# A change to a kernel

A Trainium2 kernel in raw Bass. Each change is traced through the code before it is run; then its result is given, and at the end why.

## The inputs

From the reference program:

~~~python
D_MODEL = 1024
BATCH = 1
SEQ = 512
DEPTH = 1
MOBA_HEADS = 8
MOBA_HEAD_DIM = 64
MOBA_BLOCK = 256
MOBA_TOPK = 3
MOBA_Q_CHUNK = 32
GLA_HEADS = 4
GLA_DK = D_MODEL // 2 // GLA_HEADS
GLA_DV = D_MODEL // GLA_HEADS
GLA_GATE_RANK = 16
GLA_GATE_TAU = 16.0
GLA_CHUNK = 64
T5_BUCKETS = 32
T5_MAX_DIST = 128
D_FF = 4 * D_MODEL
EPS = 1e-6
MOBA_WIDTH = MOBA_HEADS * MOBA_HEAD_DIM
GLA_K_WIDTH = GLA_HEADS * GLA_DK
GLA_V_WIDTH = GLA_HEADS * GLA_DV
IN_SPLIT_SIZES = (MOBA_WIDTH, MOBA_WIDTH, MOBA_WIDTH,
                  GLA_K_WIDTH, GLA_K_WIDTH, GLA_V_WIDTH, GLA_GATE_RANK, GLA_V_WIDTH,
                  D_MODEL, D_MODEL)
IN_SPLIT_POINTS = tuple(sum(IN_SPLIT_SIZES[:i + 1]) for i in range(len(IN_SPLIT_SIZES) - 1))
D_IN = sum(IN_SPLIT_SIZES)
DEPTH_2 = 2
FOX_HEADS = 8
FOX_HEAD_DIM = 64
FOX_WIDTH = FOX_HEADS * FOX_HEAD_DIM
RET_HEADS = 4
RET_HEAD_DIM = 128
RET_WIDTH = RET_HEADS * RET_HEAD_DIM
MIX_WIDTH = FOX_WIDTH + RET_WIDTH
D_FF_2 = 4 * D_MODEL
def setup_inputs(seed=0):
    out = dict(first_inputs(seed))
    for name, value in second_inputs(seed + 1).items():
        if name != "x":
            out[name + "_2"] = value
    return out
def setup_inputs(seed=0):
    import zlib
    import numpy as np
    out = dict(_drawn_inputs(seed))
    spreads = {}
    factors = {'moba_q_norm_g': 8.0,
     'moba_k_norm_g': 8.0,
     'gla_gate_bias': 3.581,
     'gla_out_norm_g': 3.25,
     'ret_gn_g_2': 8.0}
    for name, (base, spread) in spreads.items():
        noise = np.random.default_rng([zlib.crc32(name.encode()), seed]).standard_normal(out[name].shape)
        drawn = base * np.exp(spread * noise) if base else spread * noise
        out[name] = jnp.asarray(drawn.astype(out[name].dtype))
    for name, factor in factors.items():
        out[name] = (out[name] * factor).astype(out[name].dtype)
    return out
~~~

## The kernel

This version passes the check below. Parts that the changes do not touch are left out, as marked.

~~~python
from contextlib import ExitStack
import numpy as np
import concourse.bass as bass
from concourse import mybir
F32 = mybir.dt.float32
F32R = mybir.dt.float32r
U32 = mybir.dt.uint32
ALU = mybir.AluOpType
ACT = mybir.ActivationFunctionType
AX = mybir.AxisListType
KB = 1024
S = 512
# ... lines 13 to 17 left out
WHOLE = slice(0, S)
# ... lines 19 to 48 left out
        self.handle, self.n, self.at = handle, 0, {}
    def up(self, *key, by=1):
        self.n += by
        if Signal.counting:
            assert key not in self.at, key
            self.at[key] = self.n
        assert self.at[key] == self.n, key
        return self.handle, by
    def mark(self, key):
        if Signal.counting:
            self.at[key] = self.n
        assert self.at[key] == self.n, key
    def __getitem__(self, key):
        key = key if isinstance(key, tuple) else (key,)
        return self, (self.at.get(key, 0) if Signal.counting else self.at[key])
class Waits:
    def __init__(self, e):
        self.e, self.past = e, {}
    def wait_ge(self, *events):
        most = {}
        for signal, value in events:
            if value > max(self.past.get(signal, 0), most.get(signal, 0)):
                most[signal] = value
        for signal, value in most.items():
            self.past[signal] = value
            self.e.wait_ge(signal.handle, value)
class Counting:
    def same(self, *args, **kw):
        return self
    matmul = transpose = activation = tensor_tensor = scalar_tensor_tensor = tensor_scalar = same
    tensor_copy = memset = copy_predicated = tensor_tensor_scan = tensor_tensor_reduce = same
# ... lines 80 to 86 stand in the diff
        self.cols(w_in, 1536, 1792)
        self.pair(w_in, 2)
        self.cols(w_in, 1792, 2176)
        self.pair(w_in, 3)
        self.cols(w_in, 2176, 2560)
        self.values(w_in, 2560, 3584)
        self.cols(w_in, 3584, 3600)
        self.cols(w_in, 3600, 4624)
        self.cols(w_in, 4624, 5648)
        self.cols(w_in, 5648, 6672)
        for c in (0, 512):
            self.slab(w_bm, 0, 4, c, c + 512, "B")
        self.gates = len(self.slabs)
        self.cols(w_bg, 0, 1024)
        self.cols(w_out, 0, 1024)
# ... lines 102 to 108 stand in the diff
            self.pair(w_in2[L], 1 - L)
            self.cols(w_in2[L], 1536, 1544)
            self.values(w_in2[L], 1024, 1536)
            self.cols(w_in2[L], 1544, 1672)
            self.pair(w_in2[L], 2)
            self.cols(w_in2[L], 1672, 1928)
            self.pair(w_in2[L], 3)
            self.values(w_in2[L], 2568, 3080)
            self.cols(w_in2[L], 1928, 2568)
            self.cols(w_in2[L], 3080, 3592)
            self.cols(w_out2[L], 0, 1024)
# ... lines 120 to 125 stand in the diff
        nk, ncol = k1 - k0, c1 - c0
        cuts = {"T": [(0, nk, j, min(j + 128, ncol)) for j in range(0, ncol, 128)],
                "V": [(j, j + 2, 0, ncol) for j in range(0, nk, 2)],
                "B": [(0, nk, j, j + 256) for j in range(0, ncol, 256)]}[kind]
        self.pieces += [(len(self.slabs), 0, c) for c in cuts]
        self.slabs.append([(v, nk, ncol, 0)])
    def pair(self, src, j):
        v = src.rearrange("(k p) c -> p k c", p=128)
        self.pieces += [(len(self.slabs), part, (0, 8, 0, 128)) for part in range(2)]
        self.slabs.append([(v[:, :, c:c + 128], 8, 128, o) for o, c in ((0, 128 * j), (1024, 512 + 128 * j))])
    def cols(self, src, c0, c1, k0=0, k1=8):
        for c in range(c0, c1, 256):
            self.slab(src, k0, k1, c, min(c + 256, c1), "T")
    def values(self, src, c0, c1):
        for c in range(c0, c1, 512):
            for k in (0, 4):
                self.slab(src, k, k + 4, c, c + 512, "V")
    def fours(self, src, c0, c1):
        v = src.rearrange("(k p) c -> p k c", p=128)
        for c in range(c0, c1, 256):
            n = len(self.slabs)
            self.sums |= {len(self.pieces) + 1, len(self.pieces) + 2}
            self.pieces += [(n, 0, cut) for cut in ((0, 8, 0, 128), (0, 8, 0, 128), (0, 8, 0, 128), (4, 8, 128, 256))]
            self.slabs.append([(v[:, :, c:c + 256], 8, 256, 0)])
    def width(self, i):
        return self.pieces[i][2][3] - self.pieces[i][2][2]
    def tiles(self, i, stage, wh, wl, u):
        n, part, (k0, k1, c0, c1) = self.pieces[i]
        _, nk, ncol, o = self.slabs[n][part]
        src = stage[n % 2][:, o:o + nk * ncol].rearrange("p (k c) -> p k c", k=nk)[:, k0:k1, c0:c1]
        m, size = c1 - c0, (k1 - k0) * (c1 - c0)
# ... lines 157 to 161 left out
class Walk:
    def __init__(self, weights, own, high=nothing, low=nothing, sums=nothing):
        self.weights, self.own = weights, own
        self.high, self.low, self.sums = high, low, sums
        self.quads, self.rest = 0, []
        self.ring, self.slot, self.freed = [0, 1, 2, 3], {}, [None] * 7
# ... lines 168 to 176 left out
    def widen(self, *key):
        self.mark(*key)
        for u in (4, 5, 6):
            self.freed[u] = key
# ... lines 181 to 185 left out
    def release(self, i):
        self.freed[self.slot[i]] = i
# ... lines 188 to 190 left out
    def ready(self):
        return self.prepared < len(self.weights.pieces) and len(self.ring) > (self.prepared in self.weights.sums)
    def prepare(self, apart=False):
        if not self.ready():
            return None
        pieces = [self.prepared]
        if pieces[0] in self.weights.sums:
            pieces.append(pieces[0] + 1)
        slots = []
        for i in pieces:
            self.prepared += 1
            u = self.slot[i] = self.ring.pop(0)
            slots.append((i, u, self.freed[u]))
        if len(slots) == 2:
            self.sums(*slots)
# ... lines 206 to 213 left out
    def piece(self, ahead=None, more=0):
# ... lines 215 to 219 left out
        while self.prepared < min(i + (ahead or self.ahead) + more, len(self.weights.pieces), most) and self.ready():
# ... lines 221 to 238 left out
    def step(self):
# ... lines 240 to 245 left out
    def finish(self):
        while self.beside:
            self.step()
    def after(self, n, f):
        self.pending.append([n, f])
    def tick(self):
# ... lines 252 to 257 left out
        while self.credit >= 1.0:
            self.credit -= 1.0
            self.step()
    def gemm(self, x, nk, tile, evict, more=0):
        i = self.piece(more=more)
        for c in range(max(1, self.weights.width(i) // 128)):
# ... lines 264 to 335 left out
        for _ in range(n):
            yield
        f()
class Heads:
# ... lines 340 to 343 left out
    def room(self, walk, j):
        while j > 1 and not self.scored[j - 2]:
            walk.step()
# ... lines 347 to 397 left out
def build(nc, xT, w_in, gate_up, w_bm, w_bg, w_out, w_up, w_down, w_in2, w_out2, w_ff1, w_ff2,
          consts, params, out, vrev, cneg):
    ctx = ExitStack()
    with ctx:
        base = -(-nc.sbuf_base // 64) * 64
        def at(name, off_kb, shape, dt=F32):
            return nc.alloc_sbuf_tensor_at(name, shape, dt, offset=base + int(off_kb * KB))
        def signal(name):
            return Signal(ctx.enter_context(nc.semaphore(name)))
        gemm, pe_attn, pe_gla, pe_ret, pe_sum = PE = [
            signal(f"s_pe_{n}") for n in ("gemm", "attention", "gla", "retention", "sum")]
        w_low, vec_x, vec_attn, vec_gla, vec_ret, vec_norm = DVE = [
# ... lines 410 to 426 left out
        def over(*key, of=every):
            return [s[key] for s in of]
        def slot_over(freed):
            if freed is None:
                return []
            return over(*freed) if isinstance(freed, tuple) else [gemm["piece", freed]]
        weights = Weights(w_in, w_bm, w_bg, w_out, w_up, w_down, w_in2, w_out2, w_ff1, w_ff2)
        stage = [at(f"stage{i}", 8 * i, [128, 2048]) for i in range(2)]
# ... lines 435 to 439 left out
        ws = [at(f"ws{i}", 32 + 4 * i, [128, 2, 4, 128]) for i in range(4)]
        ws += [at(f"wxs{i}", 115 + off, [128, 2, 4, 128]) for i, off in enumerate((54, 62, 84))]
# ... lines 442 to 526 left out
        sums = at("x_sums", g0 + 96, [128, 4, 4])
        parking = bass.AP(tensor=vrev.tensor, offset=vrev.offset, ap=[[S, 128], [128 * S, 8], [1, S]])
# ... lines 529 to 536 left out
        def tensor(e):
            on = Waits(e)
            w = Walk(weights, PE)
            w.released = lambda i: gemm.mark(("piece", i))
            free = [[] for _ in range(8)]
            def tile(hi_x, lo_x, ready):
                def step(i, c, b, k, nk, kx=None, tok=WHOLE):
                    kx = k if kx is None else kx
                    _, hi, lo = weights.tiles(i, stage, wh, wl, w.slot[i])
                    cs_ = slice(128 * c, min(128 * c + 128, weights.width(i)))
# ... lines 547 to 553 left out
                    on.wait_ge(w_low[i])
# ... lines 555 to 557 left out
                return step
            def tile_thin(hi_x, lo_x, ready):
                def step(i, b, k):
                    _, hi, lo = weights.tiles(i, stage, wh, wl, w.slot[i])
                    m = weights.width(i)
                    both = wh[w.slot[i]][:, 0:8 * (32 + m)].rearrange("p (k c) -> p k c", k=8)
                    on.wait_ge(w_high[i], w_low[i], *ready(k), *(free[b] if k == 0 else ()))
# ... lines 565 to 568 left out
                return step
            def tile_tok(hi_x, lo_x, ready):
                def step(i, n, b, k, q):
                    _, hi, lo = weights.tiles(i, stage, wh, wl, w.slot[i])
# ... lines 573 to 576 left out
                    on.wait_ge(w_low[i])
# ... lines 578 to 580 left out
                return step
            def product(F, g, p):
                def step(i, name, piece, b, k0, k):
                    u = w.slot[i + piece]
                    _, hi, lo = weights.tiles(i + piece, stage, wh, wl, u)
# ... lines 586 to 600 left out
                    on.wait_ge(w_low[i + piece])
# ... lines 602 to 604 left out
                return step
# ... lines 606 to 656 left out
            def first_scale():
                rms_mean(("rms", 0), vec_norm["sum", 7])
# ... lines 659 to 914 left out
            for L in range(2):
# ... lines 916 to 942 left out
                def first_heads(L=L, a=a, fox=fox):
                    on.wait_ge(vec_attn["sums", L], *free[6])
                    for i in range(4):
                        t = e.transpose(banks[6][:, 8 * i:8 * i + 8], cs[:, 128 * i:128 * i + 128], ident[0:8, 0:8])
                    t.then_inc(*pe_attn.up("sums", L))
# ... lines 948 to 954 left out
                def ev_r(j, L=L, made=made):
                    def evict(i, c, b):
                        w.late[b] = True
                        def second():
# ... lines 959 to 961 left out
                        w.put_off(nothing, second)
# ... lines 963 to 1026 left out
                while not begun:
                    w.step()
                w.pace = 0.66
                for j in range(4):
                    w.gemm("P", 8, Px, frees((act_x, ("ev",))))
                w.finish()
                w.mark("retained", L)
                w.widen("wide", 1 + L)
                N = 2 * L
                Qo = tile(Qhi, Qlo, lambda k: [vec_x["Q", "out", N, k]])
                w.two("Q", Qo, [frees((vec_x, ("ev",)))] * 2)
                w.mark("norm", N)
                norm_tile(N, 0)
                norm_tile(N, 1)
                for j in range(2, 5):
                    w.gemm("Q", 8, Qo, frees((vec_x, ("ev",))), more=int(j == 4))
                    norm_tile(N, j)
                w.mark("hidden", F)
                Pn = last_three(N, F, [frees((act_x, ("up", F)))] * 4)
                for j in ff(F, ALPHA, 4, 5, Pn):
                    if j == 0:
                        w.mark("norm", N + 1)
                    norm_tile(N + 1, j)
            last_three(3, 2, None)
        def landed(i):
            n, part, _ = weights.pieces[i]
            return first_in[0, 1] if n == 0 and part else staged[n % 2][n, len(weights.slabs[n]) - 1 if n else 0]
        def turns_over(a):
            return [vec_attn["y", a, 7], vec_attn["max", a, 31], pe_attn["weighed", a, 7], pe_attn["turned", a, 31]]
        def vector(e):
            on = Waits(e)
            def low(i, u, freed):
                src, hi, lo = weights.tiles(i, stage, wh, wl, u)
                if i in weights.sums:
                    src = ws[u][:, :, :, :].rearrange("p j k c -> p (j k) c")
                on.wait_ge(landed(i), w_high[i], *slot_over(freed))
                t = e.tensor_tensor(lo, src, hi.bitcast(F32), ALU.subtract)
                m = weights.width(i)
                if m > 16:
                    t.then_inc(*w_low.up(i))
                    return
                t.then_inc(*w_low.up("low", i))
# ... lines 1069 to 1086 stand in the diff
                on.wait_ge(high)
                if scale is None:
                    t = e.tensor_tensor(lo, src, hi.bitcast(F32), ALU.subtract)
                else:
                    t = e.scalar_tensor_tensor(out=lo, in0=src, scalar=scale, in1=hi.bitcast(F32),
                                               op0=ALU.mult, op1=ALU.subtract)
                t.then_inc(*vec_x.up(*key))
            class Attention:
                def __init__(self, a, vv_, pS_, PT_, bias_of, bias_in, began):
                    self.a, self.vv, self.pS, self.PT = a, vv_, pS_, PT_
                    self.bias_of, self.bias_in, self.began = bias_of, bias_in, began
                bias = normalise = exponential = weigh = nothing
                def scores(self, n):
                    a, c, width, b, p = self.a, n, 128 * (n % 4 + 1), 4 + n % 2, self.pS[n % 4]
                    on.wait_ge(pe_attn["scores", a, n], *self.bias_in(n),
                               *([pe_attn["turned", a, n - 4]] if n > 3 else self.began(n)))
                    t = e.tensor_tensor_reduce(p[:, 0:width], banks[b][:, 0:width], self.bias_of(n), -1.0, 3.0e38,
                                               ALU.add, ALU.min, nm[:, c:c + 1])
                    t.then_inc(*vec_attn.up("max", a, n))
                def reciprocal(self, n):
                    on.wait_ge(act_attn["exp", self.a, n])
                    e.reciprocal(ri[:, n:n + 1], sm[:, n:n + 1]).then_inc(*vec_attn.up("reciprocal", self.a, n))
                def turn(self, n):
                    a, i = self.a, n % 4
                    hi, lo = (turned(x, i) for x in self.PT)
                    src = banks[6][:, 0:128 * (i + 1)].rearrange("p (j q) -> p j q", j=i + 1)
                    on.wait_ge(act_attn["high", a, n])
                    e.tensor_tensor(lo, src, hi.bitcast(F32), ALU.subtract).then_inc(*vec_attn.up("low", a, n))
                def end(self, h):
                    a = self.a
                    dst = yf[hp(h), :] if a else ym[hp(h), h // 2, :]
                    on.wait_ge(act_attn["y", a, h])
                    e.tensor_tensor(dst, banks[7][0:64, :], dst, ALU.add).then_inc(*vec_attn.up("y", a, h))
# ... lines 1120 to 1122 left out
            def queries_low(a, heads, j, src, scale):
                heads.room(w, j)
                for h in (2 * j, 2 * j + 1):
                    qs, r, other = tiles_of(a, h)[0], hp(h), hp(h + 1)
                    on.wait_ge(act_x["q high", a, h])
                    t = e.scalar_tensor_tensor(out=qs[other, :], in0=src[r, :], scalar=scale, in1=qs[r, :].bitcast(F32),
# ... lines 1129 to 1156 left out
            t5 = bass.AP(tensor=prm[:, :].tensor, offset=V_T5, ap=[[V_END, 33], [1, 8], [0, 16]])
# ... lines 1158 to 1160 left out
            for k in range(11):
# ... lines 1162 to 1166 left out
                if k == 3:
                    on.wait_ge(act_norm["first", 0])
                    e.tensor_copy(accq[:, :], sq[0][:, :]).then_inc(*vec_norm.up("sum", 0))
                elif k > 3:
                    on.wait_ge(act_norm["first", k - 3], vec_norm["sum", k - 4])
                    t = e.tensor_tensor(accq[:, :], accq[:, :], sq[(k - 3) % 2][:, :], ALU.add)
                    t.then_inc(*vec_norm.up("sum", k - 3))
# ... lines 1174 to 1195 left out
            def ev_val(m):
                def evict(i, c, b):
                    on.wait_ge(gemm["tile", i, c], act_norm["rms", 0], act_norm["first", 7], vec_norm["sum", 7])
# ... lines 1199 to 1235 left out
            def ev_thin(dst, *events):
                def evict(i, b):
                    m = weights.width(i)
# ... lines 1239 to 1241 left out
                    e.tensor_tensor(dst, dst, banks[b][0:m, :], ALU.add).then_inc(*vec_x.up("ev", i, 0))
# ... lines 1243 to 1251 left out
            def gates(hd):
# ... lines 1253 to 1255 left out
                t = e.tensor_scalar(tm2[:, :], banks[4][:, :], prm[:, V_GB + hd:V_GB + hd + 1], 0.0, ALU.add, ALU.min)
# ... lines 1257 to 1261 left out
                t = e.tensor_tensor_scan(b16[:, :], rst[:, :], tm1[:, :], 0.0, ALU.mult, ALU.add)
                t.then_inc(*vec_gla.up("scan", hd))
                first, second = (bass.AP(tensor=b16[:, :].tensor, offset=o, ap=[[S, 128], [128, 3]]) for o in (128 + 63, 127))
                on.wait_ge(vec_gla["scan", hd], *([act_gla["e", hd - 1]] if hd else []))
                e.tensor_tensor(gd, first, second, ALU.add).then_inc(*vec_gla.up("g", hd))
                half = bass.AP(tensor=b16[:, :].tensor, offset=0, ap=[[S, 128], [128, 4], [1, 64]])
                end = bass.AP(tensor=b16[:, :].tensor, offset=63, ap=[[S, 128], [128, 4], [0, 64]])
# ... lines 1269 to 1279 left out
            def gla():
# ... lines 1281 to 1286 left out
                gmb = bass.AP(tensor=gmask[:, :].tensor, offset=0, ap=[[128, 128], [0, 4], [1, 128]])
                for hd in range(4):
# ... lines 1289 to 1295 left out
                    for n in range(3):
                        b = 5 - n % 2
                        if n:
                            on.wait_ge(pe_gla["state", hd, n], act_gla["state", hd, n - 1])
                            t = e.tensor_tensor(Sst[:, 4 + n, :], Sst[:, n, :], banks[b][:, 0:256], ALU.add)
# ... lines 1301 to 1314 left out
                    e.tensor_tensor(sq[0][:, :], sq[0][:, :], sq[1][:, :], ALU.add).then_inc(*vec_gla.up("squares", hd))
# ... lines 1316 to 1362 left out
            for j in range(8):
                def ev_bg(i, c, b, j=j):
# ... lines 1365 to 1368 left out
                    e.tensor_tensor(gh[:, j, :], gh[:, j, :], gm[:, j, :], ALU.add).then_inc(*vec_gla.up("mix", j))
                w.gemm("P", 8, nothing, ev_bg)
                split_low(Qhi[:, j, :], Qlo[:, j, :], gh[:, j, :], act_x["Q", "mixed", j], ("Q", "mixed", j))
            for j in range(8):
                def ev_out(i, c, b, j=j):
                    on.wait_ge(gemm["tile", i, c], xr_in["in"], vec_x["Q", "mixed", j])
                    e.tensor_tensor(H[:, j, :], banks[b][:, :], xr[:, j, :], ALU.add).then_inc(*vec_x.up("ev", i, c))
# ... lines 1376 to 1379 left out
                on.wait_ge(act_norm["second", j])
                if j == 0:
                    e.tensor_copy(accq[:, :], sq[0][:, :]).then_inc(*vec_norm.up("sum2", 0))
                else:
                    on.wait_ge(vec_norm["sum2", j - 1])
                    t = e.tensor_tensor(accq[:, :], accq[:, :], sq[j % 2][:, :], ALU.add)
# ... lines 1386 to 1397 left out
            def x_sum(N, m):
                quarter = [[H[:, k:k + 4, sl] for sl in HALVES] for k in (0, 4)]
                one, other, op = {1: (quarter[0][0], quarter[0][1], ALU.subtract),
                                  2: (quarter[1][1], x_sums[0][:, :, :], ALU.add),
# ... lines 1402 to 1404 left out
                on.wait_ge(act_norm["final", N, 7, 1], *({2: [vec_x["T sum", F, 1]], 4: [vec_x["T sum", F, 2]]}.get(m, [])))
                e.tensor_tensor(x_sums[m - 1][:, :, :], one, other, op).then_inc(*vec_x.up("T sum", F, m))
# ... lines 1407 to 1411 left out
            def combined(F, g, p):
                key = (F, g, p)
                def after(i, name, b):
                    o = banks[b][:, 0:256]
                    second = rl[1][:, 256:512]
# ... lines 1417 to 1419 left out
                    if name == "Q5":
                        before = (F, g, 2 * p - 1) if p else (F, g - 1, 7)
                        on.wait_ge(gemm["product", i, name], vec_x["U", F, g, p], act_x["square", *before])
                        e.tensor_tensor(second, o, uu, ALU.add).then_inc(*vec_x.up("V", *key))
                    if name == "Q7":
                        on.wait_ge(gemm["product", i, name], vec_x["V", F, g, p])
                        e.tensor_tensor(second, o, second, ALU.subtract).then_inc(*vec_x.up("c22", *key))
                    if name == "Q3":
                        before = (F, g, 2 * p - 2) if p else (F, g - 1, 6)
                        on.wait_ge(gemm["product", i, name], act_x["square", *before])
                        e.tensor_tensor(rl[0][:, 256:512], o, uu, ALU.add).then_inc(*vec_x.up("c12", *key))
# ... lines 1431 to 1457 left out
            def ev_down(j, scale=None, *events):
                def evict(i, c, b):
                    on.wait_ge(gemm["tile", i, c], *h_over[j])
                    if scale:
                        t = e.scalar_tensor_tensor(out=H[:, j, :], in0=H[:, j, :], scalar=scale, in1=banks[b][:, :],
                                                   op0=ALU.mult, op1=ALU.add)
                    else:
                        t = e.tensor_tensor(H[:, j, :], H[:, j, :], banks[b][:, :], ALU.add)
# ... lines 1466 to 1477 left out
            def norm_tile(N, j):
# ... lines 1479 to 1481 left out
                else:
                    on.wait_ge(*h_over[j], vec_norm["acc", N, j - 1], *([pe_sum["centre", N]] if j > 1 else []))
                    e.tensor_tensor(accq[:, :], accq[:, :], H[:, j, :], ALU.add).then_inc(*vec_norm.up("acc", N, j))
# ... lines 1485 to 1489 left out
            def deviate(N, k, hf, add=True):
# ... lines 1491 to 1494 left out
                if k:
                    squared.append((k, hf))
                    if add and len(squared) > 1:
                        add_squares(N)
            def add_squares(N):
                while squared:
# ... lines 1501 to 1503 left out
                    t = e.tensor_tensor(acc2[:, sl], acc2[:, sl], sq[k % 2][:, sl], ALU.add)
# ... lines 1505 to 1507 left out
            def late(N, j, hf, summed, add):
                sl = HALVES[hf]
                if summed:
                    before = (j - 1, hf) if j > 5 else (7, 0) if hf else (4,)
                    on.wait_ge(vec_x["late", N, j, hf], vec_norm["acc", N, *before])
                    t = e.tensor_tensor(accq[:, sl], accq[:, sl], H[:, j, sl], ALU.add)
                    t.then_inc(*vec_norm.up("acc", N, j, hf))
                deviate(N, j, hf, add)
            def last_three(N, F, scale, nxt, last_wide=False):
# ... lines 1517 to 1519 left out
                def part(p, hf, summed=True, add=True):
                    j, sl, b = 5 + p, HALVES[hf], (low_, high_)[hf][p]
                    on.wait_ge(gemm["half", tail[p], hf], *h_over[j])
                    if scale:
                        t = e.scalar_tensor_tensor(out=H[:, j, sl], in0=H[:, j, sl], scalar=scale, in1=banks[b][:, sl],
                                                   op0=ALU.mult, op1=ALU.add)
                    else:
                        t = e.tensor_tensor(H[:, j, sl], H[:, j, sl], banks[b][:, sl], ALU.add)
# ... lines 1528 to 1532 left out
                    late(N, j, hf, summed, add)
# ... lines 1534 to 1601 left out
                part(1, 1, add=False)
# ... lines 1603 to 1608 left out
                part(2, 1, add=False)
# ... lines 1610 to 1644 left out
            for L in range(2):
# ... lines 1646 to 1663 left out
                e.tensor_scalar(lsb, zf, prm[0:8, V_BF + L:V_BF + L + 1], 0.0, ALU.add, ALU.min).then_inc(
# ... lines 1665 to 1667 left out
                e.memset(one8, 1.0).then_inc(*vec_attn.up("one", L))
                on.wait_ge(vec_attn["one", L])
                t = e.tensor_tensor_scan(cs[:, :], one8, lsg, 0.0, ALU.mult, ALU.add)
                t.then_inc(*vec_attn.up("sums", L))
                on.wait_ge(vec_attn["sums", L])
                e.tensor_scalar(lsb, cs[:, :], -1.0, None, ALU.mult).then_inc(*vec_attn.up("cneg", L))
                def first_heads(L=L, a=a, fox=fox, ph=ph[0]):
                    on.wait_ge(pe_attn["sums", L])
# ... lines 1676 to 1684 left out
                def ev_r(j, L=L, made=made, rotated=rotated, ph=ph[0]):
                    sc = 1.0 if j < 4 else float(128 ** -0.5)
                    def evict(i, c, b):
# ... lines 1688 to 1698 left out
                        def second_half():
# ... lines 1700 to 1703 left out
                            e.tensor_tensor(rdst(j), rdst(j), rb[:, :], ALU.add).then_inc(*vec_x.up("rot", L, j))
# ... lines 1705 to 1712 left out
                def ev_rv(i, n, b, L=L, centred=centred):
                    o = banks[b].rearrange("p (h d) -> p h d", h=4)
                    w.late[b] = n > 0
                    def centre():
                        on.wait_ge(gemm["tile", i, n])
                        e.tensor_reduce(sums[:, n, :], o, AX.X, ALU.add).then_inc(*vec_ret.up("sum", L, n))
                        total = bass.AP(tensor=sums[:, :, :].tensor, offset=4 * n, ap=[[16, 128], [1, 4], [0, 128]])
                        on.wait_ge(vec_ret["sum", L, n], gemm["piece", w.read_by["Q"]])
                        t = e.scalar_tensor_tensor(out=rv[:, n, :].rearrange("p (h d) -> p h d", h=4), in0=total,
                                                   scalar=-1.0 / 128, in1=o, op0=ALU.mult, op1=ALU.add)
# ... lines 1723 to 1772 left out
                while not begun:
                    w.step()
# ... lines 1775 to 1784 left out
                        rg_made[j] = [act_x["ev", i, c]]
                    w.gemm("P", 8, nothing, ev_rg)
                    gate()
                w.finish()
                gate()
                w.mark("retained", L)
                for j in range(4):
                    on.wait_ge(act_ret["sigmoid", L, j], vec_ret["gated", L, j])
                    t = e.tensor_tensor(sg[:, j, :], sg[:, j, :], yr[:, j, :], ALU.mult)
                    t.then_inc(*vec_ret.up("sg", L, j))
                for j in range(4):
                    split_low(Qhi[:, 4 + j, :], Qlo[:, 4 + j, :], sg[:, j, :], act_x["Q", "out", N, 4 + j],
                              ("Q", "out", N, 4 + j))
                w.widen("wide", 1 + L)
                h_over[:] = [[back_in["in", L]] for _ in range(8)]
                w.two("Q", nothing, (ev_down(0, ALPHA), ev_down(1, ALPHA)))
                w.mark("norm", N)
                norm_tile(N, 0)
                norm_tile(N, 1)
                for j in range(2, 5):
                    w.gemm("Q", 8, nothing, ev_down(j, ALPHA), more=int(j == 4))
                    norm_tile(N, j)
                w.mark("hidden", F)
                last_three(N, F, ALPHA, [ev_up(F, 0, j) for j in range(4)])
                for j in ff(F, ALPHA, 4, 5):
                    if j == 0:
                        w.mark("norm", N + 1)
                    norm_tile(N + 1, j)
            last_three(3, 2, None, None)
        def scalar(e):
            on = Waits(e)
            def high(i, u, freed):
# ... lines 1817 to 1823 stand in the diff
            e.dma_start(prm[:, :], params).then_inc(*prm_in.up("in", by=16))
            e.dma_start(cst[:, :], consts[:, 0:256]).then_inc(*cst_in.up("in", by=16))
            e.dma_start(cm2[:, :], consts[:, 256:512]).then_inc(*cm2_in.up("in", by=16))
            e.dma_start(oh[:, :], consts[0:33, C_OH:C_OH + 640]).then_inc(*oh_in.up("in", by=16))
            e.dma_start(gup[:, :], gate_up).then_inc(*gup_in.up("in", by=16))
            e.preload_act_table_set("natural_log_exp_and_others")
            w = Walk(weights, SCA, high=high)
            log_over = []
            h_over = [[] for _ in range(8)]
            def split_high(x, hi, src, key, *events, scale=None):
                on.wait_ge(*events, *([gemm["piece", w.read_by[x]]] if x in w.read_by else []))
                if scale is None:
                    t = e.activation(hi, src, ACT.Copy)
                else:
                    t = e.activation(hi, src, ACT.Copy, scale=scale)
                t.then_inc(*act_x.up(*key))
            class Attention:
                def __init__(self, a, pS_, PT_, began, y_began):
                    self.a, self.pS, self.PT, self.began, self.y_began = a, pS_, PT_, began, y_began
                bias = scores = reciprocal = weigh = nothing
                def normalise(self, n):
                    a, width, p = self.a, 128 * (n % 4 + 1), self.pS[n % 4]
                    on.wait_ge(vec_attn["reciprocal", a, n])
                    t = e.activation(p[:, 0:width], p[:, 0:width], ACT.Copy, scale=ri[:, n:n + 1])
                    t.then_inc(*act_attn.up("norm", a, n))
                def exponential(self, n):
                    a, c, width, p = self.a, n, 128 * (n % 4 + 1), self.pS[n % 4]
                    on.wait_ge(vec_attn["max", a, n])
                    t = e.activation(p[:, 0:width], p[:, 0:width], ACT.Exp, bias=nm[:, c:c + 1], scale=-1.0,
                                     accum_out=sm[:, c:c + 1])
                    t.then_inc(*act_attn.up("exp", a, n))
# ... lines 1855 to 1892 left out
            for k in range(11):
# ... lines 1894 to 1899 left out
                if k >= 0:
                    on.wait_ge(x_in[k // 2]["in"], *([vec_norm["sum", k - 2]] if k > 1 else []))
# ... lines 1902 to 1916 left out
            x_over = [act_norm["first", 7], vec_norm["sum", 7], vec_x["P", 0, 7]]
            def qk_square(m):
                on.wait_ge(vec_x["val", m], vec_norm["qk", m - 2] if m > 1 else vec_norm["sum", 6 + m])
# ... lines 1920 to 2043 left out
            for j in range(8):
# ... lines 2045 to 2049 left out
                e.activation(sq[j % 2][:, :], H[:, j, :], ACT.Square).then_inc(*act_norm.up("second", j))
# ... lines 2051 to 2066 left out
            def x_sum_high(F, m):
                on.wait_ge(vec_x["T sum", F, m])
                t = e.activation(x_high[m - 1][:, :, :], x_sums[m - 1][:, :, :], ACT.Copy)
                t.then_inc(*act_x.up("T high", F, m))
            def combined(F, g, p):
# ... lines 2072 to 2078 left out
                def after(i, name, b):
# ... lines 2080 to 2088 left out
                    if name == "Q3":
                        on.wait_ge(vec_x["c12", F, g, p])
                        second = rl[0][:, 256:512]
                        e.activation(second, second, ACT.Relu).then_inc(*act_x.up("relu", F, g, 2 * p))
# ... lines 2093 to 2224 left out
            for L in range(2):
# ... lines 2226 to 2249 left out
                def first_heads(L=L, a=a, fox=fox, ph=ph):
                    w.beside.append(attention_order(w, fox, Attention(
                        a, fpS, fPT, [cneg_out["out", L], vec_attn["sums", L], *ph[0]], [parked["out", L]])))
# ... lines 2253 to 2257 left out
                def ev_r(j, made=made):
                    def evict(i, c, b):
                        w.late[b] = True
                        def second():
                            made[j] = True
                            w.late[b] = False
                        w.put_off(nothing, second)
# ... lines 2265 to 2316 left out
                while not begun:
                    w.step()
                w.pace = 0.66
                rg_over = []
                for j in range(4):
                    def ev_rg(i, c, b, j=j, rg_over=rg_over, fox_over=fox_over):
                        on.wait_ge(gemm["tile", i, c], *fox_over)
                        e.activation(rg[:, j, :], banks[b][:, :], ACT.Copy).then_inc(*act_x.up("ev", i, c))
                        rg_over.append(act_x["ev", i, c])
                    w.gemm("P", 8, nothing, ev_rg)
                w.finish()
                w.mark("retained", L)
                for j in range(4):
                    on.wait_ge(rg_over[j], *fox_over)
                    e.activation(sg[:, j, :], rg[:, j, :], ACT.Sigmoid).then_inc(*act_ret.up("sigmoid", L, j))
                for j in range(4):
                    split_high("Q", Qhi[:, 4 + j, :], sg[:, j, :], ("Q", "out", N, 4 + j), vec_ret["sg", L, j],
                               *over("retained", L, of=[*PE, *DVE]))
                e.preload_act_table_set("natural_log_exp_and_others")
                w.widen("wide", 1 + L)
                w.two("Q", nothing, (ev_down(0), ev_down(1)))
                w.mark("norm", N)
                norm_tile(N, 0)
                norm_tile(N, 1)
                for j in range(2, 5):
                    w.gemm("Q", 8, nothing, ev_down(j), more=int(j == 4))
                    norm_tile(N, j)
                w.mark("hidden", F)
                last_three(N, F, [ev_up(F, 0, j) for j in range(4)])
                for j in ff(F, 4, 5):
                    if j == 0:
                        w.mark("norm", N + 1)
                    norm_tile(N + 1, j)
            last_three(3, 2, None)
# ... lines 2351 to 2356 stand in the diff
                e.dma_start(Eb[h % 2][:, :], src).then_inc(*E_in[h % 2].up(h, by=16))
            def duplicate(a, j, *events):
                for h in (2 * j, 2 * j + 1):
                    _, kh, kl = tiles_of(a, h)
                    r, other, s = hp(h), hp(h + 1), dup[j % 2][h % 2]
                    on.wait_ge(act_x["k high", a, h], *([pe_attn["scores", a, 8 * j - 9]] if j > 1 else events))
                    e.dma_start(kh[other, :], kh[r, :]).then_inc(*s.up("high", a, h, by=16))
                    on.wait_ge(vec_x["k low", a, h])
                    e.dma_start(kl[other, :], kl[r, :]).then_inc(*s.up("low", a, h, by=16))
            many = bass.AP(tensor=rev[:, :].tensor, offset=0, ap=[[640, 128], [0, 8], [1, 640]])
            on.wait_ge(vec_x["rev", 7])
            e.dma_start(vrev.rearrange("h (a b) c -> (h a) b c", b=8), many).then_inc(*vrev_out.up("out", by=16))
            load_E(0, vrev_out["out"], act_norm["rms", 0], act_norm["rtok"], *x_over)
            load_E(1)
            duplicate(0, 0, *x_over)
            load_E(2, vec_attn["max", 0, 3])
            duplicate(0, 1, *x_over)
            load_E(3, vec_attn["max", 0, 7])
            load_E(4, vec_attn["max", 0, 11])
            duplicate(0, 2)
            load_E(5, vec_attn["max", 0, 15])
            load_E(6, vec_attn["max", 0, 19])
            duplicate(0, 3)
            load_E(7, vec_attn["max", 0, 23])
            for L in range(2):
                a = 1 + L
                def load_cb(h, *events):
                    src = cneg[L][h:h + 1, :]
                    on.wait_ge(cneg_out["out", L], *events)
                    t = e.dma_start(Cb[h % 2][:, :], bass.AP(tensor=src.tensor, offset=src.offset, ap=[[0, 128], [1, S]]))
                    t.then_inc(*Cb_in[h % 2].up(L, h, by=16))
                began = over("layer", L)
                duplicate(a, L, *began)
                duplicate(a, 1 - L, *began)
                on.wait_ge(vec_attn["cneg", L])
                e.dma_start(cneg[L], lsb).then_inc(*cneg_out.up("out", L, by=16))
                load_cb(0, parked["out", L])
                load_cb(1, parked["out", L])
                for n in range(32):
                    h, i, width = n // 4, n % 4, 128 * (n % 4 + 1)
                    if i == 1 and 1 <= h < 7:
                        load_cb(h + 1, pool["bias", L, 4 * h - 1])
                    on.wait_ge(Cb_in[h % 2][L, h], vec_attn["columns", L],
                               vec_attn["max", a, n - 2] if n > 1 else parked["out", L])
                    t = e.tensor_scalar(bi[n % 2][:, 0:width], Cb[h % 2][:, 0:width],
                                        stat[:, 96 + 8 * i + h:97 + 8 * i + h], None, ALU.add)
                    t.then_inc(*pool.up("sum", L, n))
                    on.wait_ge(pool["sum", L, n], vec_x["maskf"])
                    t = e.tensor_tensor(bi[n % 2][:, width - 128:width], bi[n % 2][:, width - 128:width], maskf[:, :],
                                        ALU.add)
# ... lines 2407 to 2412 stand in the diff
            ov = out.rearrange("(k p) t -> p k t", p=128)
            def load_x(k):
                e.dma_start(H[:, 2 * k:2 * k + 2, :], xv[:, 2 * k:2 * k + 2, :]).then_inc(*x_in[k].up("in", by=16))
            for n, slab in enumerate(weights.slabs):
                for part, (v, nk, ncol, o) in enumerate(slab):
                    if n == 0 and part:
                        load_x(0)
                    dst = stage[n % 2][:, o:o + nk * ncol].rearrange("p (k c) -> p k c", k=nk)
                    s = first_in if n == 0 and part else staged[n % 2]
                    on.wait_ge(*([w_high[weights.last[n - 2]], w_low[weights.last[n - 2]]] if n > 1 else []))
                    e.dma_start(dst, v).then_inc(*s.up(n, part, by=16))
                if n == 0:
                    for k in (1, 2, 3):
                        load_x(k)
                if n == weights.gates:
                    on.wait_ge(*over("xr"))
                    e.dma_start(xr[:, :, :], xv).then_inc(*xr_in.up("in", by=16))
                for L in range(2):
                    if n == weights.layers[L] + 4:
                        on.wait_ge(act_norm["final", 1, 7, 1] if L else vec_x["P", 3, 7])
                        e.dma_start(parking, H[:, :, :]).then_inc(*parked.up("out", L, by=16))
                        on.wait_ge(gemm["tail", 1] if L else gemm["layer", 0])
                        e.dma_start(tab[:, :, :], consts[:, C_COS:C_COS + 1024].rearrange("p (a t) -> p a t", a=2)).then_inc(
                            *tab_in.up("in", L, by=16))
                        on.wait_ge(pe_sum["mean", 1, 1] if L else pe_sum["rms", 1])
                        e.dma_start(accq[:, :], consts[:, C_DEC:C_DEC + S]).then_inc(*dec0_in.up("in", L, by=16))
                    if n == weights.layers[L] + 16:
                        on.wait_ge(vec_x["Q", "out", 2 * L, 3], vec_x["rot", L, 7], *turns_over(1 + L))
                        e.dma_start(dec[:, :, :], consts[:, C_DEC + S:C_DEC + 4 * S].rearrange(
                            "p (a t) -> p a t", a=3)).then_inc(*dec_in.up("in", L, by=16))
                        e.dma_start(H[:, :, :], parking).then_inc(*back_in.up("in", L, by=16))
            for k0, n, hf in ((0, 4, 0), (4, 4, 0), (0, 2, 1), (2, 2, 1), (4, 2, 1), (6, 2, 1)):
                sl = HALVES[hf]
                on.wait_ge(*(act_norm["final", 3, k, hf] for k in range(k0, k0 + n)))
# ... lines 2447 to 2453 stand in the diff
                  *dup[0], *dup[1], tab_in, cneg_out, dec_in, dec0_in, parked, back_in, *Cb_in, stored):
            s.n = 0
        block = ctx.enter_context(nc.Block())
        @block.sync
        def _(e):
            sync(e)
        @block.gpsimd
        def _(e):
            gpsimd(e)
        @block.scalar
        def _(e):
            scalar(e)
        @block.vector
        def _(e):
            vector(e)
        @block.tensor
        def _(e):
            tensor(e)
def kernel(**inputs):
    import numpy as _np
    import concourse.bacc as _bacc
    from concourse import mybir as _mybir
    from concourse.bass_utils import run_bass_kernel_spmd as _run
    a = {k: _np.asarray(v) for k, v in inputs.items()}
    def column(v):
        return v.reshape(-1, 128).T
    prm = _np.zeros((128, V_END), _np.float32)
    prm[:, V_G1:V_G1 + 8] = column(a["norm1_g"][0])
    prm[:, V_G2:V_G2 + 8] = column(a["norm2_g"][0])
    for at, name in ((V_MQ, "moba_q_norm_g"), (V_MK, "moba_k_norm_g")):
        prm[0:64, at] = a[name][0]
# ... lines 2485 to 2511 left out
~~~

## The check

Each version is built for the chip and then run in the instruction-level simulator with its race detector on. The run must end, and the outputs must be finite and agree with the reference within bounds. A version can fail by a data race, a semaphore race, a deadlock, NaN or inf, wrong values, a read of memory that it has not written, or a refusal by the build. The simulator fills memory that was never written with NaN and refuses most reads of bytes that still belong to an earlier tile. The race detector takes semaphore waits and drains, with what follows from them, as order. Queue order serves between TensorE's matmuls and transposes, except in the row-tile case below; on another engine it does not order a compute instruction's write after an earlier compute instruction's read, whatever the distance. It also counts as data races, when nothing orders them, two engines on one PSUM bank and 32-partition quadrant, reads included; two matmuls from different row tiles of one tiling mode into one bank and quadrant; and two Pool instructions in which different Q7 cores both read or both write the same 16 partitions, the cores being counted from each operand's start partition. A wait on an engine's compute instruction covers its earlier compute instructions. Most reads of SBUF or PSUM bytes last written under another tensor's name are refused, padding included.

## Change 1, to the kernel above

~~~diff
--- before.py
+++ after.py
@@ -80,7 +80,7 @@
     reciprocal = tensor_reduce = dma_start = preload_act_table_set = then_inc = wait_ge = same
 class Weights:
     def __init__(self, w_in, w_bm, w_bg, w_out, w_up, w_down, w_in2, w_out2, w_ff1, w_ff2):
-        self.slabs, self.pieces, self.sums = [], [], set()
+        self.slabs, self.pieces, self.sums, self.places = [], [], set(), {}
         self.pair(w_in, 0)
         self.values(w_in, 1024, 1536)
         self.pair(w_in, 1)
@@ -102,7 +102,7 @@
         for g in range(4):
             self.cols(w_up, 1024 * g, 1024 * g + 1024)
             self.cols(w_down, 0, 1024, 8 * g, 8 * g + 8)
-        self.layers = []
+        self.layers, self.ends = [], []
         for L in range(2):
             self.layers.append(len(self.slabs))
             self.pair(w_in2[L], L)
@@ -120,6 +120,7 @@
             for g in range(4):
                 (self.cols if g == 0 else self.fours)(w_ff1[L], 1024 * g, 1024 * g + 1024)
                 self.cols(w_ff2[L], 0, 1024, 8 * g, 8 * g + 8)
+            self.ends.append(len(self.slabs))
         self.last = [max(i for i, p in enumerate(self.pieces) if p[0] == n) for n in range(len(self.slabs))]
     def slab(self, src, k0, k1, c0, c1, kind):
         v = src.rearrange("(k p) c -> p k c", p=128)[:, k0:k1, c0:c1]
@@ -1069,18 +1070,7 @@
                 both = wh[u][:, 0:8 * (32 + m)].rearrange("p (k c) -> p k c", k=8)
                 e.memset(both[:, :, m:32].bitcast(F32), 0.0).then_inc(*w_low.up(i))
             def weight_sums(second, third):
-                (i, u, freed), (_, v, freed_v) = second, third
-                n = weights.pieces[i][0]
-                a, b = (stage[n % 2][:, 1024 * j:1024 * j + 1024].rearrange("p (k c) -> p k c", k=4)[:, :, 0:128]
-                        for j in range(2))
-                one, other = (bass.AP(tensor=stage[n % 2][:, :].tensor, offset=o, ap=[[2048, 128], [step, 2], [256, 4], [1, 128]])
-                              for o, step in ((0, 128), (128, 1024)))
-                on.wait_ge(landed(i), *slot_over(freed), *slot_over(freed_v))
-                e.tensor_tensor(ws[u][:, :, :, :], one, other, ALU.add).then_inc(*w_low.up("sum", i))
-                on.wait_ge(w_low["sum", i])
-                e.tensor_tensor(ws[v][:, 0], ws[u][:, 1], a, ALU.add).then_inc(*w_low.up("sum of three", i))
-                on.wait_ge(w_low["sum of three", i])
-                e.tensor_tensor(ws[v][:, 1], ws[v][:, 0], b, ALU.add).then_inc(*w_low.up("sum", i + 1))
+                weights.places[second[0]] = second[1:], third[1:]
             w = Walk(weights, DVE, low=low, sums=weight_sums)
             h_over = [[] for _ in range(8)]
             def split_low(hi, lo, src, high, key, scale=None):
@@ -1817,7 +1807,7 @@
                 src, hi, lo = weights.tiles(i, stage, wh, wl, u)
                 if i in weights.sums:
                     src = ws[u][:, :, :, :].rearrange("p j k c -> p (j k) c")
-                    on.wait_ge(w_low["sum", i], *slot_over(freed))
+                    on.wait_ge(pool["weights", i], *slot_over(freed))
                 else:
                     on.wait_ge(landed(i), *slot_over(freed))
                 e.activation(hi, src, ACT.Copy).then_inc(*w_high.up(i))
@@ -2351,6 +2341,19 @@
         def gpsimd(e):
             on = Waits(e)
             x_over = [act_norm["first", 7], vec_norm["sum", 7], vec_x["P", 0, 7]]
+            def weight_sums(i):
+                (u, freed), (v, freed_v) = weights.places[i]
+                n = weights.pieces[i][0]
+                a, b = (stage[n % 2][:, 1024 * j:1024 * j + 1024].rearrange("p (k c) -> p k c", k=4)[:, :, 0:128]
+                        for j in range(2))
+                one, other = (bass.AP(tensor=stage[n % 2][:, :].tensor, offset=o, ap=[[2048, 128], [step, 2], [256, 4], [1, 128]])
+                              for o, step in ((0, 128), (128, 1024)))
+                on.wait_ge(landed(i), *slot_over(freed), *slot_over(freed_v))
+                e.tensor_tensor(ws[u][:, :, :, :], one, other, ALU.add).then_inc(*pool.up("weights", i))
+                on.wait_ge(pool["weights", i])
+                e.tensor_tensor(ws[v][:, 0], ws[u][:, 1], a, ALU.add).then_inc(*pool.up("sum of three", i))
+                on.wait_ge(pool["sum of three", i])
+                e.tensor_tensor(ws[v][:, 1], ws[v][:, 0], b, ALU.add).then_inc(*pool.up("weights", i + 1))
             def load_E(h, *events):
                 src = bass.AP(tensor=vrev.tensor, offset=vrev.offset + 127 + h * 128 * 640, ap=[[639, 128], [1, S]])
                 on.wait_ge(*events)
@@ -2407,6 +2410,8 @@
                     t.then_inc(*pool.up("bias", L, n))
                     if n in (11, 19):
                         duplicate(a, 2 + n // 16)
+                for i in sorted(i for i in weights.places if weights.layers[L] <= weights.pieces[i][0] < weights.ends[L]):
+                    weight_sums(i)
         def sync(e):
             on = Waits(e)
             xv = xT.rearrange("(k p) t -> p k t", p=128)
@@ -2447,7 +2452,7 @@
                 e.dma_start(ov[:, k0:k0 + n, sl], H[:, k0:k0 + n, sl]).then_inc(*stored.up(k0, hf, by=16))
             on.wait_ge(stored[6, 1])
         Signal.counting = True
-        for program in (sync, gpsimd, scalar, vector, tensor):
+        for program in (vector, scalar, tensor, gpsimd, sync):
             program(Counting())
         Signal.counting = False
         for s in (*every, pool, *staged, first_in, *x_in, prm_in, cst_in, cm2_in, oh_in, gup_in, xr_in, vrev_out, *E_in,
~~~

### Trace

1. The hunks in order.
 - `Weights.__init__`: a new dict `places`.
 - `self.ends` starts empty beside `self.layers`.
 - `self.ends.append(len(self.slabs))` closes each layer.
 - Vector's `weight_sums`: three adds, their waits and three `w_low` increments go; a dict store remains.
 - Scalar's `high`: the wait on `w_low["sum", i]` becomes `pool["weights", i]`.
 - GpSimd gets `weight_sums(i)`: the three adds on `stage`, `ws[u]`, `ws[v]`, incrementing `pool`.
 - GpSimd calls it after the 32 bias trips of each L.
 - The counting order becomes vector, scalar, tensor, gpsimd, sync.

2. Is `places` filled before GpSimd reads it? The block emits sync, then gpsimd, and vector only later. The counting pass now runs vector first, however, and its `Walk(..., sums=weight_sums)` stores `second[1:], third[1:]`, which is `(u, freed), (v, freed_v)`. `weights` is one object, so the dict survives into the real pass. `freed` is a key (a piece number, a tuple or None), not a counted value, so `slot_over(freed)` is evaluated with the final numbers when GpSimd emits. The unpacking matches the stored shape.

3. Does the new counting order upset another program? While counting, `__getitem__` gives `self.at.get(key, 0)`, so a wait on a signal not yet counted is 0 and is skipped. `up` counts each signal in the order of its own issuing engine. The printed loop resets `s.n` for `*every, pool, *staged` and the rest. With `places` filled, gpsimd counts its `("weights", i)` keys in the same `sorted` order as in the real pass, so the `assert self.at[key] == self.n` holds.

4. Indices. `fours` adds to `sums` the two pieces after the slab's first: with `len(self.pieces)` = P they are P+1 and P+2. `prepare` calls `sums` once per pair, with P+1 as the key. Only g = 1, 2, 3 use `fours`, with four slabs each: 12 pairs per layer, 36 Pool increments. Both members get a key, `("weights", P+1)` from the first add and `("weights", P+2)` from the third, and scalar's `pool["weights", i]` asks for exactly these. `layers[L] <= n < ends[L]` takes layer 0's slabs for L = 0 and layer 1's for L = 1, since `ends[0]` equals `layers[1]`. The earlier `w_up` uses `cols`, so no pair is left without a caller.

5. Operands. All are F32 in SBUF, 128 partitions from partition 0, three free dims at most. The last element of `other` is 128 + 1024 + 768 + 127 = 2047, inside `[128, 2048]`. No PSUM is involved, and the Trainium skill's GPSIMD page lists an elementwise `tensor_tensor` on that engine, core k serving its own 16 partitions. All operands start at partition 0, so the core split is identical throughout.

6. Within GpSimd: the second add reads `ws[u][:, 1]` from the first, with `on.wait_ge(pool["weights", i])` between; the third reads `ws[v][:, 0]` after `pool["sum of three", i]`. The same GPSIMD page says consecutive Pool instructions are no barrier, and these waits supply the order. The next pair's first add follows the third add without a wait on it. Could they touch the same slot? If the new u or v equals the old v, `slot_over` waits for `gemm["piece", P+2]`; that matmul follows `w_low[P+2]`, then `w_high[P+2]`, then `pool["weights", P+2]`, the third add. Otherwise the slots differ.

7. Readers of `ws`. Scalar waits `pool["weights", i]` before its copy. Vector's `low` keeps `on.wait_ge(landed(i), w_high[i], *slot_over(freed))`; `w_high[i]` follows the pool increment, so the removed same-engine order is replaced. Write after read: scalar's and vector's reads of the old contents precede the old piece's matmuls, which precede the release waited for. Slots 4 to 6 after `widen` carry a tuple, giving `over("wide", 1 + L)`. The line defining `every` is left out; vector leaned on that same list before its own writes. Pool's own earlier bias work is covered by vector's consumption ahead of the mark.

8. `stage` is now read by GpSimd, while sync overwrites it after `w_high[weights.last[n - 2]]` and `w_low[...]`. Does that cover the Pool reads? `last` is P+3. On scalar the printed numbering prepares P+1 and P+2 before P+3, so `w_high[P+3]` covers `w_high[P+2]`, which followed the third add, the last Pool reader of `stage`. The lines of `prepare` after the sums call are left out; nothing printed reverses this order. For the first fours slab of a layer, the middle one and the last, the chain is the same.

9. Semaphores. The staged semaphore of slab n cannot gain slab n+2's increment before Pool's wait is past, because step 8's chain passes through that wait. `pool` is incremented only by GpSimd; the check says a wait on an engine's compute instruction covers its earlier compute instructions, so consecutive increments are not ambiguous.

10. Deadlock: does scalar need a sum while Pool is held in the bias loop? Before the first pair of layer L come `cols(w_ff1, 0, 1024)` with 8 pieces and `w_ff2` with 8 more, all after `w.finish()` and `w.widen`. Attention has therefore consumed all 32 biases. Look-ahead would need to exceed 16 pieces plus those of `w_out2` to reach further back. Conversely, Pool reaches `duplicate(2, 1, *began)` only after layer 0's 12 pairs, and layer 0's feed-forward consumes every one of them before `"layer", 1` is needed. Inside a pair, Pool waits on `landed(i)` and the two freed slots, the events vector formerly waited on ahead of `low(i)`. No wait inside the pair refers to vector's low for that pair, so no cycle appears.

11. Values: the same three fp32 adds in the same order on the same bytes, so results do not move beyond rounding.

12. Weighing. The riskiest new access is GpSimd's read of `stage` against sync's reload; `pool["weights", i]` in scalar's `high`, carried by `w_high[weights.last[n - 2]]`, closes it. The emission-order hazard is closed by counting vector first. What remains uncertain lies in omitted lines of `Walk` and the memory map; the forecast is a pass.

Verdict before the run: it passes the check (chance of passing: 87 in 100).

### Result

The version failed with a data race.

~~~text
RaceCondition: Single-core race (core 0)
WRITE(wxl0_60) without proper synchronization with prior op READ(wxs0_69) which is Pool instruction #121, but this WRITE is only synchronized with Pool instructions through #120.
Prior Instruction I-1035 :  PL TensorTensor wait:S[s_pool_bias]>=65 out=[dt.float32@wxs1_70_set:[[1024, 128], [1, 512]]] in=[dt.float32@wxs0_69_set+512:[[1024, 128], [1, 512]], dt.float32@stage0_49_set:[[2048, 128], [256, 4], [1, 128]]] op=AluOpType.add  update:S[s_pool_bias]++1
Current Instruction I-6675 : DVE TensorTensor wait:S[s_act_weight_high]>=192 out=[dt.float32r@wxl0_60_set:[[1024, 128], [1, 1024]]] in=[dt.float32@wxs0_69_set:[[1024, 128], [1, 1024]], dt.float32@wxh0_59_set:[[1024, 128], [1, 1024]]] op=AluOpType.subtract  update:S[s_dve_weight_low]++1
~~~

## Trying a fix

The message sets Vector's write of `wxl0_60` against the read of `wxs0_69` by Pool instruction #121. Pool's own wait, `s_pool_bias` at 65, is 64 bias increments plus `pool["weights", i]`, so #121 is the second add, reading `ws[u][:, 1]`. The two names evidently share bytes: Vector subtracts in place. `high` waits only for `pool["weights", i]`, the first add, and `low` waits for `w_high[i]`, hence order through #120 alone. Moving the adds off Vector removed its own wait on `"sum of three"`, which had preceded `low`. A repair must order `low` of the pair's first piece after the second add. Waiting there spares Scalar, which only reads the sum. The pair's second piece is already covered: its `w_high` follows the third add.

~~~diff
--- before.py
+++ after.py
@@ -1061,5 +1061,6 @@
                 if i in weights.sums:
                     src = ws[u][:, :, :, :].rearrange("p j k c -> p (j k) c")
-                on.wait_ge(landed(i), w_high[i], *slot_over(freed))
+                on.wait_ge(landed(i), w_high[i], *slot_over(freed),
+                           *([pool["sum of three", i]] if i in weights.places else []))
                 t = e.tensor_tensor(lo, src, hi.bitcast(F32), ALU.subtract)
                 m = weights.width(i)
~~~

The wait for `pool["sum of three", i]`, 66 for this pair, puts the in-place write after #121, and `w_low[i]` carries that order to the matmuls and the slot's next use. In the counting pass the key reads 0; in the real pass it is known. The second add waits only for the first, so no cycle is added. A fault hidden behind this one, in left-out lines or the `stage` reload, is the remaining risk; a pass is expected. Chance of passing: 88 in 100.

The patched version passed the check.

The run confirms that ordering the first piece's `low` after the second add removes the reported race and that no other fault shows in this check; the patched version was not run on a chip. It is a cure: Vector now waits for GpSimd's read of the sum before it overwrites those bytes. It gives up the overlap of that subtraction, and of what follows it on Vector, with the second add; the adds stay on GpSimd. That the two names share bytes rests on the message alone: the lines that place `ws` are printed, but those that place `wl` are left out.

## Why change 1 failed

By the check's rule, a wait on an engine's compute instruction covers its earlier compute instructions, not the next. Before the change, Vector itself waited between the second and third adds, so its later in-place write was ordered by a semaphore and not by queue order. A chip is exposed too: the Trainium skill's architecture overview calls unsynchronised concurrent access by engines a real hazard. The second add could pick up low parts; that harm is not run.

The trace in hindsight. Step 7 went wrong. It said "`w_high[i]` follows the pool increment, so the removed same-engine order is replaced", but for the pair's first piece that increment belongs to the first add. It listed the readers of `ws` and never asked whether `lo` shares its bytes.

Printed lines point there. The adds write `ws[u]` only after `slot_over(freed)`, which for an integer key waits on a matmul, yet matmuls take `hi` and `lo`, not `ws`. `hi` cannot share with the sum, because `low` reads both. `ws[u]` also holds 2·4·128 = 1024 elements, the length of a full piece. That makes `lo` the likely partner.

Step 6 checked Pool's reads only against Pool's own writes. Step 11's unchanged values assumed the missing order. Step 12 ranked `stage` as the riskiest access instead of `ws[u]`, and its forecast of a pass was wrong.

To carry over. When a chain of dependent operations moves to another engine, check for each buffer that another engine later overwrites, under any name, that the waits before that write cover the last read in the chain, not only the instruction that produced the value; removed waits inside the chain may have been that cover.
